# A change to a kernel

A Trainium2 kernel in raw Bass. Each change is traced through the code before it is run; then its result is given, and at the end why.

## The inputs

From the reference program:

~~~python
D_MODEL = 1024
BATCH = 1
SEQ = 512
DEPTH = 2
CTX_LEN = 256
GRID_W = 64
EPS = 1e-6
A_WIDTH = D_MODEL // 4
A_HEADS = 4
A_HEAD_DIM = A_WIDTH // A_HEADS
CHUNK = 128
B_WIDTH = D_MODEL // 2
B_HEADS = 4
B_V_DIM = B_WIDTH // B_HEADS
B_QK_DIM = B_V_DIM // 2
ROPE_AXIS_DIM = B_QK_DIM // 2
ROPE_THETA = 10000.0
Q_BLOCK = 128
C_WIDTH = D_MODEL // 4
C_CONV = 31
MIX_WIDTH = A_WIDTH + B_WIDTH + C_WIDTH
QK_COLS = B_HEADS * 2 * B_QK_DIM
COL_A = 0
COL_Q = COL_A + 2 * A_WIDTH
COL_K = COL_Q + QK_COLS
COL_V = COL_K + QK_COLS
COL_C = COL_V + B_WIDTH
IN_COLS = COL_C + 2 * C_WIDTH
D_FF = ((8 * D_MODEL // 3 + 127) // 128) * 128
FFN_CONV = 3
F32 = jnp.float32
HEAD_DIM = 64
A_HEADS_2 = 8
A_KV_HEADS = 2
A_GROUP = A_HEADS_2 // A_KV_HEADS
B_HEADS_2 = 8
NA_ROWS = 8
NA_COLS = 16
MLA_HEADS = 16
MLA_Q_LORA = 768
MLA_KV_LORA = 256
MLA_NOPE_DIM = 64
MLA_ROPE_DIM = 32
MLA_V_DIM = 64
D_FF_2 = 2816
CONV_WIDTH = 3
N_MOD = 6
DEEPNORM_ALPHA = (2 * DEPTH) ** 0.25
def setup_inputs(seed=0):
    out = dict(first_inputs(seed))
    for name, value in second_inputs(seed + 1).items():
        if name != "x":
            out[name + "_2"] = value
    return out
def setup_inputs(seed=0):
    import zlib
    import numpy as np
    out = dict(_drawn_inputs(seed))
    spreads = {}
    factors = {'ln_v_g': 3.447,
     'ln_v_b': 7.989,
     'b_s': 7.976,
     'q_norm_g': 6.572,
     'k_norm_g': 6.123,
     'subln_g': 2.703,
     'conv_b': 8.0,
     'ln_c_g': 4.355,
     'ln_c_b': 8.0,
     'ffn_conv_b': 5.193,
     'ctx_2': 8.0,
     'c_ctx_2': 4.069,
     'l0_q_gain_2': 8.0,
     'l0_k_gain_2': 8.0,
     'l0_rpb_2': 6.536,
     'l0_ln1_b_2': 2.817,
     'l0_conv_b_2': 8.0,
     'l0_ln2_b_2': 2.819,
     'l1_cq_gain_2': 8.0,
     'l1_ckv_gain_2': 8.0,
     'l1_w_uq_2': 5.805,
     'l1_ln1_b_2': 2.945,
     'l1_conv_b_2': 36.073,
     'l1_ln2_b_2': 2.876}
    for name, (base, spread) in spreads.items():
        noise = np.random.default_rng([zlib.crc32(name.encode()), seed]).standard_normal(out[name].shape)
        drawn = base * np.exp(spread * noise) if base else spread * noise
        out[name] = __import__('jax').numpy.asarray(drawn.astype(out[name].dtype))
    for name, factor in factors.items():
        out[name] = (out[name] * factor).astype(out[name].dtype)
    return out
~~~

## The kernel

This version passes the check below. Parts that the changes do not touch are left out, as marked.

~~~python
import math
from contextlib import ExitStack, contextmanager
import numpy as np
import concourse.bass as bass
from concourse import mybir
ALU = mybir.AluOpType
ACT = mybir.ActivationFunctionType
AX = mybir.AxisListType
F32 = mybir.dt.float32
F32R = mybir.dt.float32r
P = 128
D = 1024
DC = D // P
LAT, CTX = 512, 256
TOK = LAT + CTX
NTC = TOK // P
GRID_W = 64
EPS = 1e-6
FFC = 22
HFF = FFC // 2
KMAX = HFF
CONV = 31
PAD = CONV // 2
# ... lines 24 to 29 stand in the diff
def shape_constants():
    c = np.zeros((P, CONST_COLS), np.float32)
    rot = np.zeros((2, P, P), np.float32)
    c[:, 0:128] = np.eye(P)
# ... lines 34 to 46 left out
    row, col = (pos // GRID_W).astype(np.float32), (pos % GRID_W).astype(np.float32)
# ... lines 48 to 62 left out
    def __init__(self, name, w, kc, cols, toks, k0=0, m=P, regular=False):
        self.name, self.w, self.kc, self.cols, self.toks, self.k0, self.m = name, w, kc, cols, toks, k0, m
# ... lines 65 to 70 left out
def build(nc, d, out):
# ... lines 72 to 78 left out
    for blk in range(2):
        for l in range(2):
            L = {"blk": blk, "l": l, "T": LAT if l else TOK}
            T = L["T"]
            if blk == 0:
                src = {n: d[n][l] for n in ("w_mod", "w_in", "w_out", "w_gate", "w_val", "w_down")}
# ... lines 85 to 128 left out
    with ctx:
        base = nc.sbuf_base
        arena = ctx.enter_context(nc.sbuf_tensor("arena", [P, (nc.sbuf_usable_end - base - 64) // 4], F32))
        at = [(base + 31) // 32 * 32]
        def place(name, shape, dt=F32, offset=None):
            nbytes = 4 * int(np.prod(shape[1:]))
            if offset is None:
                offset = at[0]
                at[0] += (nbytes + 31) // 32 * 32
            return nc.alloc_sbuf_tensor_at(name, shape, dt, offset=offset)
        def bank(name):
            return ctx.enter_context(nc.psum_tensor(name, [P, 1024], F32))
        X = place("X", [P, DC, TOK])
        hh0 = at[0]
        HH = place("HH", [P, DC, TOK], F32R)
        HL = place("HL", [P, DC, TOK], F32R)
        big0 = at[0]
        BIG = place("BIG", [P, 22 * TOK])
        big = lambda c: BIG[:, c * TOK:(c + 1) * TOK]
        MH = place("MH", [P, HFF, TOK], F32R, big0)
        ML = place("ML", [P, HFF, TOK], F32R, big0 + HFF * TOK * 4)
        CQH = place("CQH", [P, 6, LAT], F32R, big0)
        CQL = place("CQL", [P, 6, LAT], F32R, big0 + 6 * LAT * 4)
        CKH = place("CKH", [P, 2, TOK], F32R, big0 + 12 * LAT * 4)
        CKL = place("CKL", [P, 2, TOK], F32R, big0 + 12 * LAT * 4 + 2 * TOK * 4)
# ... lines 154 to 163 left out
        MODS = [place(f"MOD{i}", [P, 2, 48]) for i in range(2)]
        MUL = place("MUL", [P, 2, 2, DC])
# ... lines 166 to 171 left out
        ATT = place("ATT", [P, 40])
# ... lines 173 to 194 left out
        assert 8 * YPW + 24 + LAT * 8 + P * 4 <= 4 * NTC * 512
        e0 = big0 + 18 * TOK * 4
        CACC = place("CACC", [P, 2, CONVW], F32, e0)
        WSN = place("WSN", [P, 4, P], F32, e0 + 6272 + 512 * 7)
# ... lines 199 to 212 stand in the diff
        RTB = place("RTB", [P, 2, LAT], F32, vt0)
        ROTM = place("ROTM", [P, P], F32, vt0 + 8 * LAT)
        RCK = place("RCK", [P, 2, TOK], F32, vt0 + 8 * LAT + 512)
        QR = [place(f"QR{i}", [P, LAT], F32, r0 + i * LAT * 4) for i in range(4)]
        KR = place("KR", [P, TOK], F32, r0 + 4 * LAT * 4)
        QN = [place(f"QN{i}", [P, LAT], F32, r0 + 4 * LAT * 4 + TOK * 4 + i * LAT * 4) for i in range(2)]
        KN = [place(f"KN{i}", [P, TOK], F32, r0 + 6 * LAT * 4 + (1 + i) * TOK * 4) for i in range(2)]
        EXR = [place(f"EXR{i}", [P, TOK], F32, r0 + 6 * LAT * 4 + (3 + i) * TOK * 4) for i in range(3)]
        VV = HHF[:, 0:3, LAT:TOK]
        QRP = [HLF[:, 2 * i:2 * i + 2, LAT:TOK] for i in range(2)]
        VTP = [X[:, 3 * i:3 * i + 3, LAT:TOK] for i in range(2)]
        assert 12 * LAT * 4 + 4 * TOK * 4 + 6 * LAT * 4 + 6 * TOK * 4 <= 22 * TOK * 4
# ... lines 225 to 231 stand in the diff
            hi_ready = sem("hi_ready")
            lo_ready = sem("lo_ready")
            tile_done = sem("tile_done")
            tile_free = sem("tile_free")
# ... lines 236 to 240 left out
            bias_filled = sem("bias_filled")
            bias_made = sem("bias_made")
            pe_step = sem("pe_step")
            act_step = sem("act_step")
            dve_step = sem("dve_step")
# ... lines 246 to 292 left out
            s_done = sem("s_done")
            max_ready = sem("max_ready")
            exp_done = sem("exp_done")
            t_done = sem("t_done")
# ... lines 297 to 316 left out
            bias_free = sem("bias_free")
# ... lines 318 to 350 left out
        block = ctx.enter_context(nc.Block())
# ... lines 352 to 361 left out
            def one(self, sem, at=None):
                if at is None:
                    self.made[sem] = self.made.get(sem, 0) + 1
                    at = self.made[sem]
                self.last = (sem, at)
                return 1
        PARAMS = {}
        for li, L in enumerate(layers):
# ... lines 370 to 396 left out
        def par(li, n, c=0, parts=slice(0, P)):
# ... lines 398 to 400 left out
        ROW_TILES = [COND] + [tile_ for li in range(len(layers)) for tile_ in PARAMS[li][1]]
# ... lines 402 to 410 left out
        for half in range(2):
# ... lines 412 to 459 left out
        lead_next = {x.t0 + x.n: y.lead for x, y in zip(lin, lin[1:])}
        def tiles(x, body):
            for j in range(x.n):
# ... lines 463 to 468 stand in the diff
        SLOTS.update({f"H{c}": HHF[:, c, :] for c in range(4, 8)}, L7=HLF[:, 7, :])
        SLOTS.update({c: big(c) for c in range(22)})
        def attention_groups(L):
            blk, l = L["blk"], L["l"]
            halves = [slice(0, 64), slice(64, 128)]
            groups = []
            seqs = [(0, LAT, 0, NTC)] + ([(LAT, CTX, LAT // P, CTX // P)] if l == 0 else [])
            def add_group(kind, seq, **k):
                q0, nq, j0, nj = seq
                groups.append(dict(q0=q0, nq=nq, j0=j0, nj=nj, kind=kind, **k))
            if blk == 0:
                slots = ["T0", "T1"] + [12, 13, 14, 15, 2, 3]
                for h in range(4):
                    for seq in seqs:
                        add_group("diff", seq, slots=slots, maps=[(big(4 + h), big(8 + h), r) for r in halves],
                                  v=[lambda j, h=h: VT[:, j, h * P:(h + 1) * P]], rows=[slice(0, P)], dst=4 + h)
            elif l == 0:
                slots = ["T0", "T1", 5, "H4", "H5", "H6"]
                for p in range(4):
                    for seq in seqs:
                        add_group("plain", seq, slots=slots, maps=[(big(p), big(4) if p // 2 == e else KSW, halves[e]) for e in range(2)],
# ... lines 490 to 496 stand in the diff
            else:
                slots = ["T0", "T1", "T2", "E0", "E1", "E2"]
                for p in range(8):
                    add_group("mla", seqs[0], slots=slots, pair=p, rows=halves, dst=p,
                              v=[lambda j, p=p, e=e: VTP[p % 2][:, j // 2, P * (j % 2) + 64 * e:P * (j % 2) + 64 * e + 64] for e in range(2)])
            return groups
        before = dict(steps=0, rounds=0, act=0, dve=0, halves=0, pool=0, weighed=0)
        read = [(0, 0), (0, 0)]
        class Attention:
            def __init__(self, L):
# ... lines 507 to 540 left out
                for n in range(self.n):
                    m, c = n - self.lag, n - self.lag - 1
                    rr = []
                    if 0 <= m < len(self.steps):
                        G, blocks = self.steps[m]
# ... lines 546 to 568 left out
            def side(self, n, e):
                return 2 * (self.base["steps"] + n) + e
            def sides_end(self):
                return self.side(len(self.steps), 0)
            def step(self, n):
# ... lines 574 to 576 left out
            def slot(self, n, e):
                slots = self.steps[n][0]["slots"]
                return SLOTS[slots[(2 * n + e) % len(slots)]]
            def slot_turned(self, n, e):
                m = n - len(self.steps[n][0]["slots"]) // 2
                return self.turned[m, e] if m >= 0 else 0
            def half_of(self, n):
                return self.base["halves"] + sum(self.closes(m) for m in range(n))
            def ring_cols(self, n):
# ... lines 586 to 591 stand in the diff
                return slice(at, at + 256)
            def scores(self, n, e, b=0):
                G, blocks = self.steps[n]
                nk = G["nj"] * P
                ps = PS[e] if self.mla else PS[(2 * n + e) % 3]
                if self.mla:
                    return ps[:, :].rearrange("p (h k) -> p h k", h=2)[:, :, 0:nk // 2]
                return ps[:, b * nk:(b + 1) * nk]
            def probs(self, n, e, b=0):
                G, blocks = self.steps[n]
                nk = G["nj"] * P
                ex = self.slot(n, e)
                if self.mla:
                    return ex[:, 0:nk].rearrange("p (h k) -> p h k", h=2)
                return ex[:, b * nk:(b + 1) * nk]
        def top_col(n, e, b=0, k=1):
            at = 4 * (n % 2) + 2 * e + b
            return ATT[:, at:at + k]
        def sum_col(n, e, b=0, k=1):
            at = 8 + 4 * (n % 2) + 2 * e + b
            return ATT[:, at:at + k]
# ... lines 613 to 621 stand in the diff
            out = []
            for e in range(2):
                k = [i for i, c in enumerate(r["chunks"]) if c[0] == e]
                if k:
                    out.append((e, sorted({r["chunks"][i][1] for i in k}), k[0]))
            return out
# ... lines 628 to 633 stand in the diff
        def _(sp):
            w = Walk(sp)
            def load(x, j, t):
                slot = t % 2
                if t >= 2:
                    sp.wait_ge(S.lo_ready, t - 1)
                if x.name == "up":
                    gate, val, f0 = x.w
                    src, c0 = (gate, val)[j % 2]
                    pieces = [(c0 + (f0 + j // 2) * P, P)]
                else:
                    src, pieces = x.w, pieces_of[t]
                k0 = x.k0 * P
                rows = src[k0:k0 + x.kc * P, :].rearrange("(k p) m -> p k m", p=P)
                at = 0
                for c, m in pieces:
                    sp.dma_start(RAW[slot][:, 0:x.kc, at:at + m], rows[:, :, c:c + m]).then_inc(S.slab_landed[slot], 16)
# ... lines 651 to 656 left out
            def load_slabs(j):
                for m in slabs_with(j):
                    if m >= 18:
                        sp.wait_ge(S.mod_done, m - 1)
                    src = layers[0]["w_ada"][512 * (m % 2):512 * (m % 2) + 512, 256 * (m // 2):256 * (m // 2) + 256]
                    sp.dma_start(MS[m % 2][:], src.rearrange("(k p) c -> p k c", p=P)).then_inc(S.ms_landed[m % 2], 16)
            def load_blocks(li, half, name, j):
                for m in blocks_with(li, half, name, j):
                    if m < 2:
                        sp.wait_ge(S.mod_done, 48)
                    if 48 * li + m >= 2:
# ... lines 668 to 678 stand in the diff
                    tiles(x, load_mixer)
                sp.wait_ge(S.tile_done, L["w_out"].t0 + 1)
                for half in range(2):
                    for x, name in zip(L["ffn"][half], ("up", "down")):
# ... lines 683 to 686 left out
            for j, (by_dve, by_act) in enumerate(((4, 0), (5, 0), (3, 2), (0, 3))):
                if by_dve:
                    sp.wait_ge(S.out_copied_dve, by_dve)
                if by_act:
                    sp.wait_ge(S.out_copied_act, by_act)
                sp.dma_start(out[0, j * P:(j + 1) * P, :], BIG[:, j * D:(j + 1) * D]).then_inc(S.out_landed, 16)
            sp.wait_ge(S.out_landed, 16 * (LAT // P))
        @block.gpsimd
        def _(pool):
# ... lines 696 to 701 left out
            def load_rows(n):
# ... lines 703 to 705 left out
                for row, ap, cnt in ROW_TILES[n][1]:
                    if cnt < 0:
                        pool.dma_start(stage[row:row + 1, 0:64], ap.rearrange("(a n) -> a n", a=1)).then_inc(S.param_landed[n % 2], 16)
# ... lines 709 to 720 stand in the diff
                                   QR[p // 2][64 * (p % 2):64 * (p % 2) + 64, :].rearrange("p (a n) -> p a n", a=2))\
                        .then_inc(S.qrp_landed[p % 2], 16)
            def attention(A):
# ... lines 724 to 727 left out
                for n, (G, blocks) in enumerate(A.steps):
                    nk = G["nj"] * P
                    for e in range(2):
                        if A.weighed_by_pool(n, e):
                            pool.wait_ge(S.r_pool, A.by_pool[n] - (1 if G["kind"] == "near" and e == 0 else 0))
                            for b in range(len(blocks)):
# ... lines 734 to 743 stand in the diff
                        pool.wait_ge(S.s_done, A.side(4 * (p - 1), 0))
                        rope_pair(p)
            load_rows(0)
            stage_tokens(d["x"][0], LAT // P, 0)
            stage_tokens(d["ctx"][0], CTX // P, LAT // P)
            load_rows(1)
            load_rows(2)
# ... lines 751 to 764 stand in the diff
            for li, L in enumerate(layers):
                blk, l = L["blk"], L["l"]
                if li:
# ... lines 768 to 784 left out
                if blk == 0:
                    for n, dst in enumerate((COS0, SIN0)):
                        pool.dma_start(dst[:], d["ropes"][blk, n]).then_inc(S.rope_landed, 16)
# ... lines 788 to 793 left out
                elif l == 0:
                    for n, dst in enumerate((COS, SIN)):
                        pool.dma_start(dst[:], d["ropes"][blk, n]).then_inc(S.rope_landed, 16)
                    pool.dma_start(ROT[:], d["rotations"][blk]).then_inc(S.rope_landed, 16)
                else:
                    pool.dma_start(RTB[:], d["ropes"][2].rearrange("n p t -> p n t")).then_inc(S.rope_landed, 16)
# ... lines 800 to 810 stand in the diff
            add_pair(LAT)
        def norm_cols(n, toks, full):
            e = 1 if full else 2
# ... lines 814 to 818 left out
        def _(pe):
# ... lines 820 to 823 left out
            def mm(o, a, b, start, stop):
                return pe.matmul(o, a, b, start=start, stop=stop)
            def tile(t, kc, toks, hi, lo, out=None, mid=None, chunk=None, spare=False):
                slot = t % 2
                pe.wait_ge(S.hi_ready, t + 1)
                if t >= 2 and not spare:
                    pe.wait_ge(S.tile_free, t if out is not None else t - 1)
# ... lines 831 to 844 left out
            def lead(x, hi, lo, ready, order, between=None):
                pair = [(x.t0 + s, (x.t0 + s) % 2) for s in range(2)]
                for t, slot in pair:
                    pe.wait_ge(S.hi_ready, t + 1)
                    if positive(t - 1):
                        pe.wait_ge(S.tile_free, t - 1)
# ... lines 851 to 1066 left out
            def turn_chunks(batches):
                rs_read()
                for b in batches:
                    if before := w.seen(S.turn_free, 1, 2):
                        pe.wait_ge(S.turn_free, before)
                    ps = (STAT, AUX)[turns[0] % 2]
# ... lines 1073 to 1079 left out
            def rope(chunks):
                pe.wait_ge(S.rope_landed, 48 * (li + 1))
                for c in chunks:
# ... lines 1083 to 1085 left out
                    mm(AUX[:, 0:LAT], ROT[:], big(c)[:, 0:LAT], True, True).then_inc(S.rot_done, w.one(S.rot_done))
            def attention(A, L):
# ... lines 1088 to 1092 left out
                def turn(r):
                    bank_free(r)
                    bank = turn_bank(r)
                    if r["kind"] == "p":
                        m = r["step"]
                        nk = A.steps[m][0]["nj"] * P
# ... lines 1099 to 1111 left out
                    else:
                        pe.wait_ge(S.tile_free, L["heads"][r["pair"]][2].t0 + 1)
# ... lines 1114 to 1116 left out
                    last.then_inc(S.t_done, 1)
                def scores(n, part):
                    G, blocks = A.steps[n]
                    ring = 2 if A.mla else 3
                    at = G["q0"] + blocks[0] * P
                    for e in range(2):
                        if part == 0 and A.side(n, e) >= ring:
                            pe.wait_ge(S.exp_done, A.side(n, e) - ring + 1)
                    if not A.mla:
                        for e in range(2):
# ... lines 1127 to 1133 stand in the diff
                                k0, a = G["j0"] * P, at + part * P
                                last = mm(ps[:, part * nk:(part + 1) * nk], qt[rows, a:a + P], kt[rows, k0:k0 + nk], True, True)
                            if part == 1:
                                last.then_inc(S.s_done, 1)
                        return
                    p, u = G["pair"], blocks[0]
                    if part == 0 and u == 0:
                        pe.wait_ge(S.qrp_landed[p % 2], 32 * (p // 2 + 1))
                        pe.wait_ge(S.tile_free, max(x.t0 for x in L["heads"][p][:2]) + 1)
                    for half in range(2):
                        keys = slice(384 * half, 384 * half + 384)
                        for e in range(2):
                            o = A.scores(n, e)[:, half, :]
                            if part == 0:
                                rows = slice(64 * e, 64 * e + 64)
                                mm(o, QN[p % 2][rows, u * P:(u + 1) * P], KN[p % 2][rows, keys], True, False)
                            else:
                                g = 2 * half + e
                                rows = slice(32 * g, 32 * g + 32)
                                last = mm(o, QRP[p % 2][rows, u // 2, P * (u % 2):P * (u % 2) + P], KR[rows, keys], False, True)
                                if half:
                                    last.then_inc(S.s_done, 1)
                def values(r):
                    G, blocks = A.steps[r["step"]]
                    bank_free(r)
# ... lines 1159 to 1164 stand in the diff
                                      j == 0, j == G["nj"] - 1)
                    last.then_inc(S.t_done, 1)
                def step(r):
# ... lines 1168 to 1173 left out
                for n in range(A.n):
# ... lines 1175 to 1177 left out
                    if n in A.tiles:
                        x = A.tiles[n]
                        hi, lo = (CQH, CQL) if x.kc == 6 else (CKH, CKL)
# ... lines 1181 to 1194 left out
            def turn_rows(n):
                rows = ROW_TILES[n][0]
# ... lines 1197 to 1199 left out
                pe.transpose(par_bank(n)[:, 0:rows], PSTG[n % 2][0:rows, :], IDENT[0:rows, 0:rows]).then_inc(S.par_turned, w.one(S.par_turned))
            def lam_sums(o):
                pe.wait_ge(S.lam_in, w.seen(S.lam_in))
                mm(o, ONES[0:64, 0:1].to_broadcast([64, P]), LAM[0:64, 0:2], True, True).then_inc(S.lam_done, w.one(S.lam_done))
# ... lines 1204 to 1337 left out
                pe.wait_ge(S.tile_free, L["w_out"].t0 + 8)
# ... lines 1339 to 1366 left out
        def _(act):
# ... lines 1368 to 1467 left out
            def make_h_normed(T, li, k):
                for c in range(DC):
# ... lines 1470 to 1472 left out
                    for n, (a, m) in enumerate(spans(T)):
                        act.wait_ge(*w.last)
                        act.activation(TMP[c % 2][:, a:a + m], X[:, c, a:a + m], ACT.Identity, scale=MUL[:, k, n, c:c + 1],
                                       bias=MODS[li % 2][:, n, 24 * k + c:24 * k + c + 1]).then_inc(S.act_step, w.one(S.act_step))
# ... lines 1477 to 1494 left out
            def mix(c, src, toks):
                act.wait_ge(S.mix_in, w.seen(S.mix_in))
                act.wait_ge(*w.last)
                act.activation(HH[:, c, 0:toks], src[:, 0:toks], ACT.Copy).then_inc(S.mix_hi, w.one(S.mix_hi))
            def read_turns(dsts, n):
                for dst, cnt in dsts:
                    act.wait_ge(S.turned, w.seen(S.turned))
                    ps = (STAT, AUX)[turns[0] % 2]
# ... lines 1503 to 1506 left out
            def attention(A, L):
                def read_turn(r):
                    act.wait_ge(S.t_done, r["n"] + 1)
                    bank = turn_bank(r)
                    if r["kind"] == "p":
# ... lines 1512 to 1514 left out
                        for e, js, k in strips(r):
                            src = bank[:, k * P:k * P + len(js) * size].rearrange("p (j n) -> p j n", n=size)
                            last = act.activation(PTR[:, NTC * e + js[0]:NTC * e + js[-1] + 1, at], src, ACT.Copy)
                    elif r["kind"] == "v":
                        p, j0, nj = r["pair"], r["j0"], r["nj"]
# ... lines 1520 to 1540 stand in the diff
                    split_next(x.t0)
                    act.wait_ge(S.tile_done, x.t0 + 1)
                    if x.name == "q_nope":
                        act.activation(QN[p % 2][:, :], STAT[:, 0:LAT], ACT.Copy, scale=MLA_SCALE).then_inc(S.tile_free, 1)
                    elif x.name == "k_nope":
                        act.activation(KN[p % 2][:, :], STAT[:, 0:TOK], ACT.Copy).then_inc(S.tile_free, 1)
                    else:
                        act.activation(VV, STAT[:, 0:TOK].rearrange("p (a n) -> p a n", a=3), ACT.Copy).then_inc(S.tile_free, 1)
# ... lines 1549 to 1586 left out
            for li, L in enumerate(layers):
# ... lines 1588 to 1631 left out
                if blk == 0:
# ... lines 1633 to 1672 left out
                    def evac(j, t, s):
# ... lines 1674 to 1676 left out
                        ps = LIN[s % 2][:, 0:toks]
                        if 4 <= c < 12:
                            name = f"{'K' if c >= 8 else 'Q'}{c % 4}"
                            square_of(name, [LIN[s % 2]])
                            act.activation(big(c)[:, 0:toks], ps, ACT.Identity, scale=par(li, "kg" if c >= 8 else "qg"))\
                                .then_inc(S.tile_free, w.one(S.tile_free, t + 1))
                        else:
                            act.activation(big(c)[:, 0:toks], ps, ACT.Gelu_apprx_tanh if c < 4 else ACT.Copy)\
                                .then_inc(S.tile_free, w.one(S.tile_free, t + 1))
# ... lines 1686 to 1694 left out
                        if j == 12:
                            for n in range(2):
                                act.wait_ge(S.gmlp_scaled, 2 * li + n + 1)
                                act.activation(big(2 + n)[:, 0:T], big(2 + n)[:, 0:T], ACT.Identity, bias=par(li, "vb", n)).then_inc(S.gmlp_ready, 1)
# ... lines 1699 to 1703 left out
                    for n in range(2):
# ... lines 1705 to 1708 left out
                        act.activation(HH[:, 6 + n, 0:T], big(16 + n)[:, 0:T], ACT.Copy).then_inc(S.mixed_hi, 1)
                    attention(L["attention"], L)
# ... lines 1711 to 1713 left out
                        mix(2 + c, big(4 + c), T)
                elif l == 0:
                    def evac(j, t, s):
# ... lines 1717 to 1725 stand in the diff
                        for i in VALUES_AT.get(j, ()):
                            read_turns([(VTG[:, :, :] if i == 0 else VTB[:, :, (i - 1) * P:i * P], NTC)], P)
                        if 0 <= j - QK_AT < 5:
# ... lines 1729 to 1733 left out
                else:
                    def evac(j, t, s):
# ... lines 1736 to 1740 left out
                        if j < 2:
                            act.wait_ge(*w.last)
                            act.activation(RCK[:, j, :], LIN[s % 2][:, 0:TOK], ACT.Copy)\
                                .then_inc(S.tile_free, w.one(S.tile_free, t + 1))
                        elif j == 2:
                            act.wait_ge(*w.last)
                            act.activation(KR[:, :], LIN[s % 2][:, 0:TOK], ACT.Copy)\
                                .then_inc(S.tile_free, w.one(S.tile_free, t + 1))
                        else:
# ... lines 1750 to 1756 left out
                            act.activation(RCQ[:, k, :], LIN[s % 2][:, 0:LAT], ACT.Copy)\
                                .then_inc(S.tile_free, w.one(S.tile_free, t + 1))
# ... lines 1759 to 1761 left out
                        if j == 4:
                            for c in range(2):
                                act.wait_ge(S.mix_in, w.seen(S.mix_in))
                                act.wait_ge(*w.last)
                                act.activation(CKH[:, c, :], RCK[:, c, :], ACT.Copy).then_inc(S.mix_hi, w.one(S.mix_hi))
# ... lines 1767 to 1772 left out
                    def to(dst, toks, scale=1.0):
                        def evac(j, t, s):
                            act.wait_ge(S.tile_done, t + 1)
                            src = LIN[t % 2][:, 0:toks]
# ... lines 1777 to 1857 left out
        def _(dve):
# ... lines 1859 to 1966 left out
            def make_h(toks, normed, which, A, B, before=None):
                def lo(c):
                    dve.wait_ge(S.h_hi, w.seen(S.h_hi))
                    dve.wait_ge(*w.last)
                    if normed is not None:
                        sp = spans(toks)
# ... lines 1973 to 1980 left out
                for c in range(DC):
# ... lines 1982 to 1984 left out
                    src = X[:, c, 0:toks]
                    sp = spans(toks)
# ... lines 1987 to 2003 left out
            def rope(chunks, rows=slice(0, P), tabs=(COS, SIN), src=big, at=0, tmp=TMP[0]):
                for c in chunks:
# ... lines 2006 to 2011 left out
                    dve.tensor_tensor(x, x, tabs[0][rows, 0:LAT], ALU.mult).then_inc(S.dve_step, w.one(S.dve_step))
                    dve.wait_ge(*w.last)
                    dve.tensor_tensor(x, x, tmp[rows, 0:LAT], ALU.add).then_inc(S.dve_step, w.one(S.dve_step))
            def attention(A, L):
                def read_turn(r):
                    dve.wait_ge(S.t_done, r["n"] + 1)
                    bank = turn_bank(r)
                    if r["kind"] == "p":
                        at = A.ring_cols(r["step"])
                        size = at.stop - at.start
                        for e, js, k in strips(r):
                            src = bank[:, k * P:k * P + len(js) * size].rearrange("p (j n) -> p j n", n=size)
# ... lines 2024 to 2051 stand in the diff
                            dve.tensor_scalar(top_col(n, e), all_top, -1.0, None, ALU.mult).then_inc(S.max_ready, 1)
                        elif len(blocks) == 2:
                            nk = G["nj"] * P
                            both = PS[(2 * n + e) % 3][:, 0:2 * nk].rearrange("p (b k) -> p b k", b=2)
                            dve.tensor_reduce(top_col(n, e, 0, 2), both, AX.X, ALU.max, negate=True).then_inc(S.max_ready, 1)
                        else:
                            dve.tensor_reduce(top_col(n, e), A.scores(n, e), AX.XY if A.mla else AX.X, ALU.max, negate=True)\
                                .then_inc(S.max_ready, 1)
                def invert(n, e):
                    G, blocks = A.steps[n]
# ... lines 2062 to 2070 stand in the diff
                    G, blocks = A.steps[n]
                    nk, k = G["nj"] * P, len(blocks)
                    invert(n, 1)
                    if G["kind"] == "near":
                        return
                    dve.wait_ge(*w.last)
                    if A.diff:
                        dve.tensor_scalar(inverse_col(n, 1, 0, k), inverse_col(n, 1, 0, k), LAM[:, 5:6], None, ALU.mult)\
                            .then_inc(S.dve_step, w.one(S.dve_step))
                        return
                    for b in range(k):
                        ex = A.slot(n, 1)[:, b * nk:(b + 1) * nk]
                        last = dve.tensor_scalar(ex, ex, inverse_col(n, 1, b), None, ALU.mult)
                    last.then_inc(S.dve_weighed, 1)
                def subtract_maps(n):
                    G, blocks = A.steps[n]
                    nk = G["nj"] * P
# ... lines 2088 to 2474 left out
                dve.wait_ge(S.tile_free, L["w_out"].t0 + 8)
# ... lines 2476 to 2580 left out
~~~

## The check

Each version is built for the chip and then run in the instruction-level simulator with its race detector on. The run must end, and the outputs must be finite and agree with the reference within bounds. A version can fail by a data race, a semaphore race, a deadlock, NaN or inf, wrong values, a read of memory that it has not written, or a refusal by the build. The simulator fills memory that was never written with NaN and refuses most reads of bytes that still belong to an earlier tile.

## Change 1, to the kernel above

~~~diff
--- before.py
+++ after.py
@@ -24,6 +24,7 @@
 CONVW = LAT + PAD + CTX
 YPW = CONVW + 2 * PAD
 MASKED = -1e30
+NEAR = 256
 MLA_SCALE = 96 ** -0.5
 DEEPNORM_ALPHA = 4 ** 0.25
 CONST_COLS = 128 + 2 + 2 + 1
@@ -199,14 +200,14 @@
         WST = place("WST", [P, 4, P], F32, e0 + 6272 + 512)
         BST = place("BST", [P, 2, P], F32, e0 + 6272 + 512 * 5)
         assert 8 * CONVW <= 6272 and 6272 + 512 * 11 <= 4 * TOK * 4
-        BIAS = [[place(f"BIAS{r}{i}", [P, 14 * 64], F32, at0 + i * 3584) for i in range(2)]
+        BIAS = [[place(f"BIAS{r}{i}", [P, 4 * NEAR], F32, at0 + i * 16 * NEAR) for i in range(2)]
                 for r, at0 in enumerate((e0, big0 + 2 * TOK * 4))]
         PTR = place("PTR", [P, 2 * NTC, LAT], F32, pt0)
         VRAW = place("VRAW", [P, 4, TOK], F32, vt0)
         VTB = place("VTB", [P, NTC, 512], F32, big0 + 14 * TOK * 4)
         HHF = place("HHF", [P, DC, TOK], F32, hh0)
         HLF = place("HLF", [P, DC, TOK], F32, hh0 + DC * TOK * 4)
-        VTG = place("VTG", [P, NTC, P], F32, e0 + 2 * 3584)
+        VTG = place("VTG", [P, NTC, P], F32, e0 + 32 * NEAR)
         KSW = TMP[2]
         r0 = big0 + 12 * LAT * 4 + 4 * TOK * 4
         RCQ = place("RCQ", [P, 6, LAT], F32, pt0)
@@ -225,7 +226,7 @@
         PS = [bank(f"PS{i}") for i in range(4)]
         LIN = PS[0:2]
         STAT, AUX = PS[2], PS[3]
-        biasd = nc.dram_tensor("bias_rows", (64, 120 * 64), F32, kind="Internal").ap()
+        biasd = nc.dram_tensor("bias_rows", (64, 120 * 32), F32, kind="Internal").ap()
         def sem(name):
             return ctx.enter_context(nc.semaphore(name))
         class S:
@@ -463,6 +464,25 @@
                 body(j, x.t0 + j, j % 2)
         def up_place(up, j, s):
             return AUX if up.lead and j == 2 else LIN[s % 2]
+        def query_cols(u):
+            return list(range(16 * u + 8, 16 * u + 24)) if u < 3 else [*range(8), *range(56, 64)]
+        def grid_block(x, u):
+            g = x.rearrange("p (r c) -> p r c", c=GRID_W)
+            if u < 3:
+                return g[:, :, 16 * u + 8:16 * u + 24]
+            return g.rearrange("p r (g k) -> p r g k", k=8)[:, :, 0:8:7, :]
+        def by_columns(x, c):
+            if 6 <= c < 10:
+                inner = x[:, 0:LAT].rearrange("p (r c) -> p r c", c=GRID_W)[:, :, 8:56]
+                return [(slice(0, 384), inner.rearrange("p r (u c) -> p u r c", u=3)),
+                        (slice(384, LAT), grid_block(x[:, 0:LAT], 3)), (slice(LAT, TOK), x[:, LAT:TOK])]
+            return [(slice(0, LAT), x[:, 0:LAT].rearrange("p (r u c) -> p u r c", u=4, c=16)), (slice(LAT, TOK), x[:, LAT:TOK])]
+        def near_keys(x, u):
+            if u < 3:
+                return x[:, P * u:P * u + NEAR]
+            return x.rearrange("p (b n) -> p b n", n=P)[:, 0:4:3, :]
+        def near_values(u, k):
+            return u + k if u < 3 else 3 * k
         QK_CHUNKS, QK_AT, VALUES_AT = (4, 0, 1, 2, 3), 6, {2: (0, 1), 3: (2,), 4: (3,), 5: (4,)}
         SLOTS = {f"T{i}": TMP[i] for i in range(3)}
         SLOTS.update({f"E{i}": EXR[i] for i in range(3)})
@@ -490,7 +510,7 @@
                                   v=[lambda j, p=p: VTG[:, j, 64 * (p // 2):64 * (p // 2) + 64]] * 2, rows=halves, dst=p)
                 for p in range(4):
                     for seq in seqs:
-                        add_group("plain" if seq[0] else "near", seq, pair=p,
+                        add_group("plain" if seq[0] else "near", seq if seq[0] else (0, LAT, 0, 4), pair=p,
                                   slots=[0, 1] + ([5 + p, 9 + p] if p else ["H7", "L7"]) + ["T0", "T1", "T2", 5],
                                   maps=[(big(6 + p), big(10 + p), halves[e]) for e in range(2)],
                                   v=[lambda j, c=64 * (2 * p + e): VTB[:, j, c:c + 64] for e in range(2)], rows=halves, dst=4 + p)
@@ -586,6 +606,11 @@
                 blocks = self.steps[n][1]
                 at = 256 * (self.half_of(n) % 2) + P * (blocks[0] % 2)
                 return slice(at, at + P * len(blocks))
+            def out_parts(self, n, x, c):
+                G, blocks = self.steps[n]
+                if G["kind"] == "near":
+                    return [(slice(P * (u % 2), P * (u % 2) + P), grid_block(x[:, c, 0:LAT], u)) for u in (blocks[-1] - 1, blocks[-1])]
+                return [(slice(0, 256), x[:, c, self.out_cols(n)])]
             def out_cols(self, n):
                 G, blocks = self.steps[n]
                 at = G["q0"] + P * (blocks[-1] - 1)
@@ -613,9 +638,6 @@
         def inverse_col(n, e, b=0, k=1):
             at = 16 + 4 * (n % 4) + 2 * e + b
             return ATT[:, at:at + k]
-        def ctx_sum(n, e, k=1):
-            at = 36 + 2 * (n % 2) + e
-            return ATT[:, at:at + k]
         for L in layers:
             L["attention"] = Attention(L)
         def strips(r):
@@ -628,6 +650,13 @@
         OUT_BANKS = (STAT, AUX, LIN[0], LIN[1])
         def out_half(j, half):
             return BIG[:, j * D + 512 * half:j * D + 512 * half + 512], OUT_BANKS[j][:, 512 * half:512 * half + 512]
+        def shaped(x, like):
+            n = len(like.shape)
+            if n == 2:
+                return x
+            if n == 3:
+                return x.rearrange("p (r c) -> p r c", c=like.shape[2])
+            return x.rearrange("p (r g c) -> p r g c", g=like.shape[2], c=like.shape[3])
         def turn_bank(r):
             return AUX[:, 512 * (r["n"] % 2):512 * (r["n"] % 2) + 512]
         @block.sync
@@ -668,11 +697,30 @@
                         sp.wait_ge(S.mod_summed, 48 * li + m - 1)
                     sp.dma_start(MS[m % 2][:].rearrange("p k c -> p (k c)"), d["mod_turned"][li, m * P:(m + 1) * P, :])\
                         .then_inc(S.ms_landed[m % 2], 16)
+            def load_bias(p):
+                slots = biasd.rearrange("(u i) (b r n) -> i u b (r n)", u=4, b=2, n=16)
+                for e in range(2):
+                    for r in range(8):
+                        r0 = (2 * p + e) * 15 + 7 - r
+                        dst = BIAS[p % 2][e][16 * r:16 * r + 16, :].rearrange("p (u b n) -> p u b n", u=4, b=2)
+                        for b in range(2):
+                            sp.dma_start(dst[:, :, b, :], slots[:, :, b, r0 * 16:r0 * 16 + P]).then_inc(S.bias_landed[p % 2], 16)
+            def load_biases(A):
+                sp.wait_ge(S.bias_made, 16 * 109)
+                load_bias(0)
+                near = [n for n, (G, _) in enumerate(A.steps) if G["kind"] == "near"]
+                sp.wait_ge(S.s_done, A.side(near[0], 1) + 1)
+                load_bias(1)
+                for p in (2, 3):
+                    sp.wait_ge(S.bias_free, 8 * (p - 1))
+                    load_bias(p)
             for li, L in enumerate(layers):
                 first = lin.index(L["w_in"])
                 ffn0 = lin.index(L["ffn"][0][0])
                 for x in lin[first:ffn0]:
                     def load_mixer(j, t, s, x=x):
+                        if x is L["w_out"] and li == 2 and j == 2:
+                            load_biases(L["attention"])
                         load(x, j, t)
                         if x.name == "w_in" and li == 0:
                             load_slabs(j)
@@ -709,12 +757,6 @@
                         pool.dma_start(stage[row:row + 1, 64:128], ap.rearrange("(a n) -> a n", a=1)).then_inc(S.param_landed[n % 2], 16)
                     else:
                         pool.dma_start(stage[row:row + cnt, :], ap.rearrange("(r n) -> r n", n=P)).then_inc(S.param_landed[n % 2], 16)
-            def load_bias(p):
-                for e in range(2):
-                    for half in range(2):
-                        r0 = (2 * p + e) * 15 + (1 - half)
-                        pool.dma_start(BIAS[p % 2][e][64 * half:64 * half + 64, :], biasd[:, r0 * 64:(r0 + 14) * 64])\
-                            .then_inc(S.bias_landed[p % 2], 16)
             def rope_pair(p):
                 for e in range(2):
                     pool.dma_start(QRP[p % 2][64 * e:64 * e + 64, :, :],
@@ -734,10 +776,6 @@
                                 ex = A.slot(n, e)[:, b * nk:(b + 1) * nk]
                                 last = pool.tensor_scalar(ex, ex, inverse_col(n, e, b), None, ALU.mult)
                             last.then_inc(S.pool_weighed, 1)
-                    if G["kind"] == "near" and blocks == [0] and G["pair"] < 3:
-                        if G["pair"]:
-                            pool.wait_ge(S.bias_free, 8 * G["pair"])
-                        load_bias(G["pair"] + 1)
                     if A.mla and n % 4 == 1 and 1 <= n // 4 < 7:
                         p = n // 4 + 1
                         pool.wait_ge(S.hd_ready, p // 2 + 1)
@@ -751,14 +789,20 @@
             def fill_bias():
                 pool.memset(MASK[:], MASKED).then_inc(S.pool_step, w.one(S.pool_step))
                 pool.wait_ge(*w.last)
-                for k in range(8):
+                for k in range(4):
                     pool.dma_start(biasd.rearrange("c (a n) -> (c a) n", a=2)[:, k * 480:(k + 1) * 480], MASK[:]).then_inc(S.bias_filled, 16)
-                pool.wait_ge(S.bias_filled, 128)
+                pool.wait_ge(S.bias_filled, 64)
                 rpb = d["l0_rpb_2"].rearrange("h r c -> (h r) c")
-                flat = biasd.rearrange("c (r k) -> c r k", k=64)
-                for c in range(64):
+                flat = biasd.rearrange("c (b r k) -> c b r k", b=2, k=16)
+                for row in range(64):
+                    u, c = row // 16, query_cols(row // 16)[row % 16]
                     start = min(max(c - 8, 0), 48)
-                    pool.dma_start(flat[c, :, start:start + 16], rpb[:, start - c + 15:start - c + 31]).then_inc(S.bias_made, 16)
+                    split = 16 - start % 16
+                    block = start // 16 - u if u < 3 else start // 48
+                    for b, a, n, k in ((block, 16 - split, split, 0), (block + 1, 0, 16 - split, split)):
+                        if n:
+                            pool.dma_start(flat[row, b, :, a:a + n], rpb[:, start - c + 15 + k:start - c + 15 + k + n],
+                                           allow_slow_non_contiguous=n == 1).then_inc(S.bias_made, 16)
             def add_pair(T):
                 pool.wait_ge(S.sq_single, w.seen(S.sq_single, DC) - 3)
                 pool.tensor_tensor(HLF[:, 3, 0:T], HLF[:, 3, 0:T], HLF[:, 4, 0:T], ALU.add).then_inc(S.pool_pair, 1)
@@ -800,11 +844,9 @@
                     pool.dma_start(ROTM[:], d["rotations"][1]).then_inc(S.rope_landed, 16)
                     add_pair(layers[li - 1]["T"])
                 if blk == 1 and l == 0:
-                    pool.wait_ge(S.bias_made, 16 * 64)
                     pool.wait_ge(S.kv_in, w.seen(S.kv_in))
                     pool.dma_start(KSW[0:64, :], big(4)[64:128, :]).then_inc(S.swap_landed, 16)
                     pool.dma_start(KSW[64:128, :], big(4)[0:64, :]).then_inc(S.swap_landed, 16)
-                    load_bias(0)
                 attention(L["attention"])
                 if blk == 1:
                     add_pair(L["T"])
@@ -1127,7 +1169,11 @@
                             qt, kt, rows = G["maps"][e]
                             ps = PS[(2 * n + e) % 3]
                             nk = G["nj"] * P
-                            if nk == TOK:
+                            if G["kind"] == "near":
+                                a = NEAR * part
+                                keys = kt[rows, LAT:TOK] if part else near_keys(kt[rows, 0:LAT], blocks[0])
+                                last = mm(ps[:, a:a + NEAR], qt[rows, at:at + P], keys, True, True)
+                            elif nk == TOK:
                                 a, m = ((0, 512), (512, 256))[part]
                                 last = mm(ps[:, a:a + m], qt[rows, at:at + P], kt[rows, a:a + m], True, True)
                             else:
@@ -1159,6 +1205,18 @@
                     pe.wait_ge(S.pt_ready, A.copied[r["step"]][0])
                     pe.wait_ge(S.pt_dve, A.copied[r["step"]][1])
                     at = 256 * (A.half_of(r["step"]) % 2)
+                    if G["kind"] == "near":
+                        for j in (2, 3):
+                            for e, rows in enumerate(G["rows"]):
+                                mm(turn_bank(r)[rows, 0:256], G["v"][e](LAT // P + j - 2), PTR[:, NTC * e + j, at:at + 256], j == 2, False)
+                        for u in (blocks[-1] - 1, blocks[-1]):
+                            a = P * (u % 2)
+                            for j in range(2):
+                                for e, rows in enumerate(G["rows"]):
+                                    last = mm(turn_bank(r)[rows, a:a + P], G["v"][e](near_values(u, j)), PTR[:, NTC * e + j, at + a:at + a + P],
+                                              False, j == 1)
+                        last.then_inc(S.t_done, 1)
+                        return
                     for j in range(G["nj"]):
                         for e, rows in enumerate(G["rows"]):
                             last = mm(turn_bank(r)[rows, 0:256], G["v"][e](G["j0"] + j), PTR[:, NTC * e + j, at:at + 256],
@@ -1520,21 +1578,21 @@
                         last = act.activation(VTP[p % 2][:, j0 // 2:(j0 + nj) // 2, :],
                                               bank[:, 0:nj * P].rearrange("p (a n) -> p a n", n=256), ACT.Copy)
                     else:
-                        c, cols = A.steps[r["step"]][0]["dst"], A.out_cols(r["step"])
-                        last = act.activation(big(c)[:, cols] if A.diff else HH[:, c, cols], bank[:, 0:256], ACT.Copy)
+                        c = A.steps[r["step"]][0]["dst"]
+                        if A.diff:
+                            last = act.activation(big(c)[:, A.out_cols(r["step"])], bank[:, 0:256], ACT.Copy)
+                        else:
+                            for cols, dst in A.out_parts(r["step"], HH, c):
+                                last = act.activation(dst, shaped(bank[:, cols], dst), ACT.Copy)
                     last.then_inc(S.pt_ready, 1)
                 def exps(n, e):
                     G, blocks = A.steps[n]
-                    if G["kind"] != "near" and A.slot_turned(n, e):
+                    if A.slot_turned(n, e):
                         act.wait_ge(S.t_done, A.slot_turned(n, e))
                     act.wait_ge(S.max_ready, A.side(n, e) + 1)
                     for b in range(len(blocks)):
                         ex, ps, top, total = A.probs(n, e, b), A.scores(n, e, b), top_col(n, e, b), sum_col(n, e, b)
-                        if G["kind"] == "near":
-                            act.activation(ex[:, 0:LAT], ex[:, 0:LAT], ACT.Exp, bias=top, accum_out=total)
-                            last = act.activation(ex[:, LAT:TOK], ps[:, LAT:TOK], ACT.Exp, bias=top, accum_out=ctx_sum(n, e))
-                        else:
-                            last = act.activation(ex, ps, ACT.Exp, bias=top, accum_out=total)
+                        last = act.activation(ex, ps, ACT.Exp, bias=top, accum_out=total)
                     last.then_inc(S.exp_done, 1)
                 def read_tile(n):
                     x, p = A.tiles[n], n // 4 + 1
@@ -1717,9 +1775,13 @@
                         c = L["order"][j]
                         act.wait_ge(S.tile_done, t + 1)
                         act.wait_ge(*w.last)
-                        act.activation(VRAW[:, c - 14, :] if c >= 14 else big(c), LIN[s % 2][:, 0:TOK], ACT.Copy,
-                                       scale=0.125 if 10 <= c < 14 else 1.0)\
-                            .then_inc(S.tile_free, w.one(S.tile_free, t + 1))
+                        if c < 6:
+                            act.activation(big(c), LIN[s % 2][:, 0:TOK], ACT.Copy).then_inc(S.tile_free, w.one(S.tile_free, t + 1))
+                        else:
+                            dst = VRAW[:, c - 14, :] if c >= 14 else big(c)
+                            for cols, src in by_columns(LIN[s % 2][:, 0:TOK], c):
+                                last = act.activation(shaped(dst[:, cols], src), src, ACT.Copy, scale=0.125 if 10 <= c < 14 else 1.0)
+                            last.then_inc(S.tile_free, w.one(S.tile_free, t + 1))
                         if 0 <= j + 1 - QK_AT < 5:
                             square_single(big(QK_CHUNKS[j + 1 - QK_AT]), TOK)
                     def early(j):
@@ -2024,28 +2086,27 @@
                             last = dve.tensor_copy(PTR[:, NTC * e + js[0]:NTC * e + js[-1] + 1, at], src)
                     else:
                         dve.wait_ge(S.pt_ready, r["act_done"])
-                        c, cols = A.steps[r["step"]][0]["dst"], A.out_cols(r["step"])
-                        last = dve.tensor_tensor(HL[:, c, cols], bank[:, 0:256], HH[:, c, cols].bitcast(F32), ALU.subtract)
+                        c = A.steps[r["step"]][0]["dst"]
+                        for (cols, lo), (_, hi) in zip(A.out_parts(r["step"], HL, c), A.out_parts(r["step"], HHF, c)):
+                            last = dve.tensor_tensor(lo, shaped(bank[:, cols], lo), hi, ALU.subtract)
                     last.then_inc(S.pt_dve, 1)
                 def maxima(n, late=()):
                     G, blocks = A.steps[n]
                     u = blocks[0]
                     if G["kind"] == "near" and u == 0:
-                        dve.wait_ge(S.bias_landed[G["pair"] % 2], 64 * (G["pair"] // 2 + 1))
+                        dve.wait_ge(S.bias_landed[G["pair"] % 2], 512 * (G["pair"] // 2 + 1))
                     for e in range(2):
                         if e:
                             for r in late:
                                 read_turn(r)
                         dve.wait_ge(S.s_done, A.side(n, e) + 1)
                         if G["kind"] == "near":
-                            if A.slot_turned(n, e):
-                                dve.wait_ge(S.t_done, A.slot_turned(n, e))
-                            ex, ps = A.probs(n, e), A.scores(n, e)
-                            b = BIAS[G["pair"] % 2][e][:, (6 - 2 * u) * 64:(6 - 2 * u) * 64 + LAT]
+                            ps = A.scores(n, e)
+                            b = BIAS[G["pair"] % 2][e][:, NEAR * u:NEAR * u + NEAR]
                             ctx_top, all_top = ATT[:, 32 + e:33 + e], ATT[:, 34 + e:35 + e]
-                            dve.tensor_reduce(ctx_top, ps[:, LAT:TOK], AX.X, ALU.max).then_inc(S.dve_step, w.one(S.dve_step))
+                            dve.tensor_reduce(ctx_top, ps[:, NEAR:2 * NEAR], AX.X, ALU.max).then_inc(S.dve_step, w.one(S.dve_step))
                             dve.wait_ge(*w.last)
-                            dve.tensor_tensor_reduce(out=ex[:, 0:LAT], in0=ps[:, 0:LAT], in1=b, scale=1.0, scalar=ctx_top,
+                            dve.tensor_tensor_reduce(out=ps[:, 0:NEAR], in0=ps[:, 0:NEAR], in1=b, scale=1.0, scalar=ctx_top,
                                                      op0=ALU.add, op1=ALU.max, accum_out=all_top)\
                                 .then_inc(S.bias_free, w.one(S.bias_free))
                             dve.wait_ge(*w.last)
@@ -2062,9 +2123,6 @@
                     k = len(blocks)
                     dve.wait_ge(S.exp_done, A.side(n, e) + 1)
                     total, inverse = sum_col(n, e, 0, k), inverse_col(n, e, 0, k)
-                    if G["kind"] == "near":
-                        dve.tensor_tensor(total, total, ctx_sum(n, e), ALU.add).then_inc(S.dve_step, w.one(S.dve_step))
-                        dve.wait_ge(*w.last)
                     done = S.r_pool if A.weighed_by_pool(n, e) else S.dve_step
                     dve.reciprocal(inverse, total).then_inc(done, w.one(done))
                 def weigh(n):
~~~

### Trace

1. Hunks in order.
 - `NEAR = 256`.
 - BIAS tiles become `4 * NEAR` wide (4096 bytes each); VTG moves to `e0 + 32 * NEAR`.
 - `biasd` becomes (64, 3840).
 - New helpers cover column-block order, near keys and near values.
 - Near groups take `(0, LAT, 0, 4)`.
 - `out_parts` is added, `ctx_sum` dropped, `shaped` added.
 - Bias loads move from the gpsimd queue to sync, inside `load_mixer` (`bias_made`, `s_done`, `bias_free`, `bias_landed`).
 - `fill_bias` writes split windows.
 - PE near scores and values change, as do the ACT copies, exps and w_in evacuation.
 - DVE low parts, maxima and invert change.

2. Space. `e0` is chunk 18. BIAS0 takes e0..e0+8192 and VTG 3072 bytes more, to 11264, under 4*3072 = 12288. BIAS1 starts at chunk 2 and spans 8192 bytes, ending 14336 bytes after big0. Chunk 5 starts at 15360, so slot 5 is untouched; chunks 2, 3 and part of 4 are covered. VTB is chunks 14 to 17, so it is disjoint.

3. Geometry. Is every allowed key inside the 256? For u<3 query columns are 16u+8..16u+23, `start` runs 16u..16u+15, and keys end at 16u+30, inside column blocks u and u+1. For u=3, columns 0..7 start at 0 and 56..63 start at 48, giving blocks 0 and 3. `near_keys` takes 128u..128u+256, or `0:4:3`; `near_values` gives u, u+1 or 0, 3. These agree.

4. Bias fill. Viewed as 128 rows, `biasd` has 1920 columns = 4*480, and `bias_filled` reaches 64. Row i of u=0: start i, split 16-i. At i=0 one DMA (a=0, n=16). At i=8 two (block 0, a=8, n=8; block 1, a=0, n=8, k=8). At i=15 the pieces are n=1 and n=15. Counts: 3*(1+30)=93, plus 16 for u=3, makes 109, matching `16 * 109`. For u=3, block+1 may be 2, but n is then 0 and the index is never formed. Window entry `start - c + 15 + k` is key column minus query column plus 15, as it should be.

5. Bias load. `r0 = (2p+e)*15 + 7 - r`; key row kr reads r0+kr, the offset kr-r+7. First r0: 7. Last head 7, r=0: 112, ending at 120*16 = 1920 exactly; r=7 gives 105. Source [16,4,128] matches destination [16,4,128]. Partition 16r+i matches the query order r, then column. DMAs per pair: 2*8*2 = 32, so 512, matching `512 * (G["pair"] // 2 + 1)`.

6. Does the sync queue hang or overwrite early? It blocks at w_out j=2 after tiles 0 and 1 are loaded. Load j=1 waited for `lo_ready` of the last w_in tile, far past the previous layer's use of chunks 18 to 20. Pair 1 waits for `s_done` of the first near step; PE starts and completes matmuls in program order, so all plain reads of chunks 2 to 4 are over. Pairs 2 and 3 wait for `bias_free` 8 and 16; DVE gives 4*2 per pair, so all of pair 0, then pair 1, has been consumed. Attention needs only bias from this queue by then: a w_out tile 2 split cannot precede use of tile 0. No cycle appears. Each `bias_landed` semaphore receives its second 512 only after DVE passed the first wait.

7. Evacuation. For c=6, `inner` becomes [P,3,8,16]; `shaped` with g=8, c=16 gives [P,3,8,16] on 384 columns. Block 3 is [P,8,2,8] on 128. For c=10 and c=14, [P,4,8,16] on 512. Context stays linear. Partition plus three free dims fits the four-dimensional operand. Only the last activation increments; ScalarE is strict FIFO by the Trainium skill's PSUM page, and the increment follows the last piece.

8. Scores. Part 0 writes 0:256, part 1 writes 256:512 of one 2 KiB bank. The second `start` clears bits, not data, and no accumulation is open there. u=3 moves a [64,2,128] operand into 256 columns: equal element counts. The Trainium skill does not say whether the builder compares ranks; no printed line rejects it.

9. Maxima. DVE has one PSUM input and one SBUF input, and writes fp32 back to PSUM in place. Fp32 writes there are legal and only one tensor input is in PSUM. ACT reads after `max_ready`, issued behind `dve.wait_ge(*w.last)`; PE rewrites that bank only after `exp_done`. ATT 32..35 stays DVE's.

10. Slot reuse. DVE no longer writes `ex`; did its `slot_turned` wait vanish with it? `exps` now takes it for every kind on ACT, the new writer. Step 20 is the first near step (4*5 plain steps): 22 takes T0, T1 and waits on step 18, their last user; 23 takes T2 and 5 and waits on step 19. Chunk 6 as a slot belongs to pair 1, after PE finished pair 0's queries. This closes. One accumulator now covers 512 columns, so dropping `ctx_sum` and its addition is consistent.

11. Values. Context j=2 starts 0:256 for rows 0..63 and 64..127, which are different quadrants; the Trainium skill's PSUM page says the clear is per bank and quadrant. j=3 adds, then u=0 and 1 add into columns 0:128 and 128:256 without a start. Bits are set on all 256 columns, so on the chip all accumulate. PTR j=2,3 are context probabilities; values 4 and 5 are context tokens. PTR j=0,1 pair with near blocks.

12. Output. `out_parts` for blocks (2,3) writes [P,8,16] and [P,8,2,8] back into token order; ACT and DVE use identical shapes. HHF sits at HH's bytes, and DVE waits `pt_ready` before reading. Chunk 7 as a slot of pair 0 is finished long before pair 3 writes dst 7.

13. Unseen: the Attention constructor chooses blocks per step and chunks from `nj`. With nj=4, pairing two blocks would break maxima; that line is left out, so no fault rests on it.

14. Forecast: every printed count and layout agrees. The riskiest new access is the SP write of BIAS1 over chunks 2 to 4, closed by `sp.wait_ge(S.s_done, A.side(near[0], 1) + 1)`. Residual risk lies in the unseen step builder and the three-dimensional matmul operand. A pass is expected.

Verdict before the run: it passes the check (chance of passing: 82 in 100).

### Result

The version read memory that it had not written, or went out of bounds.

~~~text
RuntimeError: Attempt to read data for sbuf tensor HHF_115 (id: 73) accessed memory that's potentially conflicting with
  - HH_50 (line 139, 
~~~

## Why change 1 failed

Another version passed the same check. Against the failing version:

~~~diff
--- before.py
+++ after.py
@@ -1214,7 +1214,7 @@
                             for j in range(2):
                                 for e, rows in enumerate(G["rows"]):
                                     last = mm(turn_bank(r)[rows, a:a + P], G["v"][e](near_values(u, j)), PTR[:, NTC * e + j, at + a:at + a + P],
-                                              False, j == 1)
+                                              False, j == 1 and u == blocks[-1])
                         last.then_inc(S.t_done, 1)
                         return
                     for j in range(G["nj"]):
@@ -2087,8 +2087,8 @@
                     else:
                         dve.wait_ge(S.pt_ready, r["act_done"])
                         c = A.steps[r["step"]][0]["dst"]
-                        for (cols, lo), (_, hi) in zip(A.out_parts(r["step"], HL, c), A.out_parts(r["step"], HHF, c)):
-                            last = dve.tensor_tensor(lo, shaped(bank[:, cols], lo), hi, ALU.subtract)
+                        for (cols, lo), (_, hi) in zip(A.out_parts(r["step"], HL, c), A.out_parts(r["step"], HH, c)):
+                            last = dve.tensor_tensor(lo, shaped(bank[:, cols], lo), hi.bitcast(F32), ALU.subtract)
                     last.then_inc(S.pt_dve, 1)
                 def maxima(n, late=()):
                     G, blocks = A.steps[n]
~~~

The deciding rule comes from the stated check and the message: the simulator refuses most reads of bytes that still belong to an earlier tile. Here ownership follows the name of the tensor that wrote.

`HHF` is placed at `hh0`, the same bytes as `HH`. In ACT's `read_turn`, the changed code writes the output through `A.out_parts(r["step"], HH, c)`, so those bytes belong to `HH`. DVE then waits for `pt_ready` and reads `hi` from `A.out_parts(r["step"], HHF, c)`. The message names both sides: a read of `HHF_115` conflicting with `HH_50`. The instruction is not printed. The repair points to this subtraction, because its only other hunk changes a matmul stop flag and no SBUF read. Its first use is likely in a plain step with `dst=p`, since `out_parts` serves plain groups too.

The second hunk of the repair restores a read through `HH` with `hi.bitcast(F32)`. Reading through `HH`, it satisfies the ownership check; address, bits and order stay the same, so it changes no value. The removed line, `HH[:, c, cols].bitcast(F32)`, protected the passing kernel in the same way.

Only the checker objects. Both names give the same SBUF bytes and four-byte elements, and the `pt_ready` wait is kept, so a chip would read the same data (not run). The other hunk, on the stop flag, does not bear on this message.

The trace in hindsight. Step 12 went wrong: "HHF sits at HH's bytes, and DVE waits `pt_ready` before reading." It took equal addresses plus a semaphore as enough, and did not ask under which name the bytes had been written. The printed diff showed it: ACT's loop passes `HH`, DVE's loop passes `HHF`, and the removed line read `HH` with a bitcast. The check's text says that most reads of bytes that still belong to an earlier tile are refused.

Step 14 ranked the bias load as the riskiest access and listed the matmul operand and the step builder as the residual risk. It therefore passed over the read whose tensor name had changed from `HH` to `HHF`.

Step 11 never looked at the stop flag `j == 1`, which closes once per query block. The passing version alters it, but no run shows that it fails alone; the Trainium skill's PSUM page says `last_mm` has no observable effect on hardware. The counts recheck: 109 fill DMAs, 512 per bias pair, source rows that end at 120 (the last is 119), and 14336 bytes for BIAS1 below chunk 5 at 15360.

To carry over. When a change reads existing bytes through another tensor placed at the same address, check that the last writer used that same name. In this simulator, correct ordering and equal bytes do not make the read legal.
